# A change to a kernel

A Trainium2 kernel in raw Bass. Each change is traced through the code before it is run; then its result is given, and at the end why.

## The inputs

From the reference program:

~~~python
D_MODEL = 1024
BATCH = 1
SEQ = 256
DEPTH = 2
GRID_W = 64
NA_HEADS = 8
NA_HEAD_DIM = 64
NA_WIDTH = NA_HEADS * NA_HEAD_DIM
NA_WIN_R = 8
NA_WIN_C = 16
DA_HEADS = 4
DA_HEAD_DIM = 64
DA_V_DIM = 2 * DA_HEAD_DIM
DA_WIDTH = DA_HEADS * DA_V_DIM
MIX_WIDTH = NA_WIDTH + DA_WIDTH
IN_COLS = 4 * NA_WIDTH + 4 * DA_WIDTH
Q_BLOCK = 128
T5_BUCKETS = 32
T5_MAX_EXACT = 8
T5_MAX_DIST = 128
NORM_EPS = 1e-6
SUBLN_EPS = 1e-5
N_A_LAYERS = DEPTH // 2
N_B_LAYERS = DEPTH - N_A_LAYERS
POOL_WINDOWS = (2, 4, 8, 16)
N_POOL_GROUPS = len(POOL_WINDOWS)
POOL_GROUP = D_MODEL // N_POOL_GROUPS
HEAD_DIM = 128
N_HEADS = D_MODEL // HEAD_DIM
MOBA_BLOCK = 256
MOBA_TOPK = 3
Q_CHUNK = 64
D_FF = ((8 * D_MODEL // 3 + 255) // 256) * 256
ROPE_THETA = 10000.0
EPS = 1e-6
N_SUBLAYERS = 3
N_MOD = 3 * N_SUBLAYERS
MACARON_WEIGHT = 0.5
_drawn_inputs = setup_inputs
def setup_inputs(seed=0):
    out = dict(first_inputs(seed))
    for name, value in second_inputs(seed + 1).items():
        if name != "x":
            out[name + "_2"] = value
    return out
def setup_inputs(seed=0):
    import zlib
    import numpy as np
    out = dict(_drawn_inputs(seed))
    spreads = {}
    factors = {'norm_g': 5.13,
     'na_rpb': 4.675,
     'subln_g': 8.0,
     'final_g': 4.998,
     'kv_norm_2': 5.571,
     'k_norm_2': 8.0,
     'q_norm_2': 8.0}
    for name, (base, spread) in spreads.items():
        noise = np.random.default_rng([zlib.crc32(name.encode()), seed]).standard_normal(out[name].shape)
        drawn = base * np.exp(spread * noise) if base else spread * noise
        out[name] = __import__('jax').numpy.asarray(drawn.astype(out[name].dtype))
    for name, factor in factors.items():
        out[name] = (out[name] * factor).astype(out[name].dtype)
    return out
~~~

## The kernel

This version passes the check below. Parts that the changes do not touch are left out, as marked.

~~~python
import math
from contextlib import ExitStack
import numpy as np
import concourse.bass as bass
from concourse import mybir
ALU = mybir.AluOpType
ACT = mybir.ActivationFunctionType
AX = mybir.AxisListType
F32 = mybir.dt.float32
F32R = mybir.dt.float32r
P = 128
D = 1024
T = 256
NT = T // P
KC = D // P
# ... lines 16 to 22 left out
NH, DH = 8, 128
# ... lines 24 to 29 left out
N_VEC = 20
QUIET = (("pool", ("up", 0, 1)), ("kv", ("up", 1, 0)))
ADA_RING = 4
ACT_T = {8: 0, 10: 1, **{4 * g + 2: g - 1 for g in range(3, NG)}}
K_MEAN, K_T = {7: 0, 12: 1}, {19: 0, 20: 1}
SUM_STEPS = (5, 7, 9, 11, 12, 14, 15, 18, 22, 29)
POOL_IN = (0, 5, 7, 9, 10, 11, 12, 13, 14, 15)
POOL_UP = (0, *range(5, 2 * NG, 2))
# ... lines 38 to 44 stand in the diff
ADA_BANK = 7
W_IN_ORDER = (2048, 2560, 3072, 0, 512, 1024, 3584, 1536)
IN_GROUPS = (("q", "b"), ("k", "b"), ("v", "b"), ("q", "a"), ("k", "a"), ("v", "a"), ("g", "b"), ("g", "a"))
class Signals:
    def __init__(self, ctx, nc, known):
        self.ctx, self.nc, self.known = ctx, nc, known
        self.sems, self.count, self.seen = {}, {}, {}
    def sem(self, kind):
        if kind not in self.sems:
            self.sems[kind] = self.ctx.enter_context(self.nc.semaphore(kind))
        return self.sems[kind]
    def inc(self, kind, *key):
        self.count[kind] = self.count.get(kind, 0) + 1
        assert (kind, key) not in self.seen, (kind, key)
        self.seen[kind, key] = self.count[kind]
        return self.sem(kind), 1
    def same(self, kind, key, other, other_key):
        self.seen[kind, key] = (other, self.seen[other, other_key])
    def at(self, kind, *key):
        assert not self.known or (kind, key) in self.known, (kind, key)
        value = self.known.get((kind, key), 1)
        if isinstance(value, tuple):
            kind, value = value
        return self.sem(kind), value
# ... lines 69 to 76 left out
    units, first = [], {}
    def column_groups(name, w, groups):
        first[name] = len(units)
# ... lines 80 to 84 left out
        first[name] = len(units)
# ... lines 86 to 89 left out
        column_groups(("up", layer, i), ffn_in[layer, i],
                      [((g * GC, (g + 1) * GC), (DFF + g * GC, DFF + (g + 1) * GC)) for g in range(NG)])
# ... lines 92 to 99 left out
    column_groups("kv", w_kv, [((c, c + 512),) for c in range(0, 2 * D, 512)])
# ... lines 101 to 118 left out
def program(nc, known, x_in, w_in, w_out, ffn_in, ffn_out, pool_w, w_kv, w_q, w_o, ada_w, kv_ada_w,
            norm_cols, ada_b_cols, c_cols, na_bias, t5_bias, lam_rows, sub_cols, qk_rows,
            pool_cols, rope, causal, window_weights, identity, out):
    units, first = weight_units(w_in, w_out, ffn_in, ffn_out, pool_w, w_kv, w_q, w_o)
# ... lines 123 to 143 left out
    for v, half in HALVES:
# ... lines 145 to 159 left out
    with ExitStack() as ctx:
        S = Signals(ctx, nc, known.get("signals", {}))
        job_bank, acc_bank = Banks(known.get("jobs", {})), Banks(known.get("accs", {}))
# ... lines 163 to 171 left out
        hn = sb("hn", [P, NT, D])
# ... lines 173 to 178 left out
        mods = sb("mods", [P, N_VEC, KC])
# ... lines 180 to 189 left out
        trig_w = sb("trig_w", [P, 2, NT, 4, DH // 2])
# ... lines 191 to 209 left out
        kvT = sb("kvT", [P, NH, T])
# ... lines 211 to 216 left out
        with ExitStack() as four:
            q2T = sb("q2T", [P, NH, T], where=four)
            qk = sb("qk", [P, NT, D], where=four)
            rot = sb("rot", [P, NT, D], where=four)
# ... lines 221 to 223 left out
            cross = sb("cross", [P, 512], where=four)
        ps = ctx.enter_context(nc.psum_tensor("ps", [P, 8, 512], F32))
# ... lines 226 to 239 left out
        def bank(b, n=1):
            return ps[:, b:b + n, :].rearrange("p b c -> p (b c)")
        def st(i, n=1):
            return stat[:, i:i + n]
        NORMS = {"a0": (0, None), "a1": (1, None), "f00": (3, (0, 1)), "pool": (4, (3, 4)),
                 "f01": (5, (6, 7)), "kv": (9, (9, 10)), "f10": (6, (11, 12)), "moba": (7, (14, 15)),
                 "f11": (8, (17, 18))}
        pool_units = set()
        for layer in range(DEPTH):
            pool_units |= {first["in", layer] + k for k in POOL_IN}
            pool_units |= {first["out", layer] + k for k in POOL_OUT}
            for i in range(2):
                pool_units |= {first["up", layer, i] + k for k in (*POOL_UP, *POOL_UP_FIRST.get((layer, i), ()))}
                pool_units |= {first["down", layer, i] + k for k in POOL_DOWN}
# ... lines 254 to 260 stand in the diff
        NA_PAIRS = HEADS_NA // 2
        NA_SCORES, NA_PT, NA_OUT = (21, 23, 25, 27), (24, 26, 28, 30), (25, 27, 29, 31)
        GATE_AT = {"b": group_end(6), "a": group_end(7)}
        YT_AT = {29: 0, 31: 1}
        def short_work(layer, s):
# ... lines 266 to 282 left out
        def mb_heads(c):
            return range(4 * c, 4 * c + 4)
# ... lines 285 to 301 left out
        def _(sp):
            sp.dma_start(x[:, 0, :], x_in[0:P, :]).then_inc(x_in_sem[0], 16)
            for u in range(NU):
# ... lines 305 to 315 left out
                if u == 2:
                    for to, src in consts:
                        sp.dma_start(to, src).then_inc(const_in, 16)
# ... lines 319 to 327 left out
            for t in range(NT):
                sp.wait_ge(*S.at("x_ready", "end", t))
# ... lines 330 to 336 left out
        def _(pool):
            pool.memset(minus_half[:], -0.5).then_inc(*S.inc("minus_half_ready"))
            pool.wait_ge(*S.at("minus_half_ready"))
            def rsqrt(at, n, *key):
                pool.wait_ge(*S.at("mean_ready", *key))
                pool.tensor_tensor(st(at, n), st(at, n), minus_half[:, 0:n], ALU.pow).then_inc(
                    *S.inc("rsqrt_ready", *key))
            def low(u):
                if u in pool_units and not (("w_lo_pool", (u,)) in S.seen):
                    pool.wait_ge(*S.at("w_hi_ready", u))
                    for c in range(0, UNIT, LOW_PIECE):
                        piece = slice(c, c + LOW_PIECE)
                        ins = pool.tensor_tensor(w_lo[:, u % RAW, piece], raw[:, u % RAW, piece],
                                                 w_hi[:, u % RING, piece].bitcast(F32), ALU.subtract)
                    ins.then_inc(*S.inc("w_lo_pool", u))
                    S.same("w_lo_ready", (u,), "w_lo_pool", (u,))
            def low_first(u):
                if u in shared_units:
                    pool.wait_ge(*S.at("w_hi_ready", u))
                    for c in range(0, UNIT // 2, LOW_PIECE):
                        piece = slice(c, c + LOW_PIECE)
                        ins = pool.tensor_tensor(w_lo[:, u % RAW, piece], raw[:, u % RAW, piece],
                                                 w_hi[:, u % RING, piece].bitcast(F32), ALU.subtract)
                    ins.then_inc(*S.inc("w_lo_first", u))
            def link(ins):
                n = S.count.get("pool_chain", 0)
                ins.then_inc(*S.inc("pool_chain", n))
                pool.wait_ge(S.sem("pool_chain"), n + 1)
            def rope_keys(g):
                pool.wait_ge(*S.at("kv_copied", g))
                pool.wait_ge(*S.at("trig_ready"))
                for t in range(NT):
                    src = qk[:, t, g * 512:(g + 1) * 512].rearrange("p (h d) -> p h d", d=DH)
                    dst = rot[:, t, g * 512:(g + 1) * 512].rearrange("p (h d) -> p h d", d=DH)
                    half = DH // 2
                    cw1, sw2, cw2, sw1 = (trig_w[:, 1, t, i, :].unsqueeze(1).broadcast_to([P, 4, half])
                                          for i in range(4))
                    x1, x2, o1, o2 = src[:, :, 0:half], src[:, :, half:DH], dst[:, :, 0:half], dst[:, :, half:DH]
                    if t or g:
                        pool.wait_ge(*S.at("roped", "k", g if t else 0, 0 if t else 1))
                    c1, c2 = cross[:, 0:256], cross[:, 256:512]
                    c1, c2 = (c.rearrange("p (h d) -> p h d", h=4) for c in (c1, c2))
# ... lines 379 to 386 left out
                    pool.tensor_tensor(dst, dst, st(48 + 8 * g + 4 * t, 4).unsqueeze(2).broadcast_to([P, 4, DH]),
                                       ALU.mult).then_inc(*S.inc("roped", "k", g, t))
# ... lines 389 to 416 left out
            low(first["pool"])
            low(first["up", 0, 1])
            rsqrt(1, 1, "pool", 1)
            rsqrt(0, 1, "f01", 0)
            low(first["up", 0, 1] + 1)
            low(first["up", 0, 1] + 2)
            rsqrt(1, 1, "f01", 1)
            low_parts(("up", 0, 1))
            low_parts(("down", 0, 1))
            norm("kv", first["kv"] - 1)
            for s in range(16):
                if column_fill(s):
                    low_parts("kv", column_fill(s))
                if s in K_MEAN:
                    rsqrt(48 + 8 * K_MEAN[s], 2 * 4, "k", K_MEAN[s])
                    rope_keys(K_MEAN[s])
            low_parts(("up", 1, 0))
            low_parts(("down", 1, 0))
# ... lines 435 to 450 stand in the diff
        @block.scalar
        def _(act):
            done = [0]
            def fill(upto):
                while done[0] <= min(upto, NU - 1):
                    u = done[0]
                    act.wait_ge(raw_in[u % RAW], raw_value(u))
                    if u >= RING:
                        act.wait_ge(*S.at("unit_used", u - RING))
                    act.activation(w_hi[:, u % RING, :], raw[:, u % RAW, :], ACT.Copy).then_inc(
                        *S.inc("w_hi_ready", u))
                    done[0] += 1
            def norm_stat(name, t, squares=hn):
                act.wait_ge(*S.at("x_ready", name, t))
                act.activation(squares[:, t, :], x[:, t, :], ACT.Square, accum_out=st(t)).then_inc(
                    *S.inc("squares_ready", name, t))
            def norm_scale(name, t, into=hn):
                act.wait_ge(*S.at("rsqrt_ready", name, t))
                act.wait_ge(*S.at("squares_ready", name, t))
                act.activation(into[:, t, :], x[:, t, :], ACT.Copy, scale=st(t)).then_inc(
                    *S.inc("x_hat_ready", name, t))
            def high_part(name, t, half, kind="xT_done"):
# ... lines 473 to 475 left out
                act.activation(hi[:, :, t * P:(t + 1) * P], bank(b).rearrange("p (k c) -> p k c", k=4),
                               ACT.Copy).then_inc(*S.inc("h_hi_ready", name, t, half))
# ... lines 478 to 496 left out
            def norm(name, last, front=norm_front):
# ... lines 498 to 505 left out
                if shift is not None:
                    act.wait_ge(*S.at("mod_ready", NORMS[name][1][1]))
# ... lines 508 to 514 left out
            def copy_pT(into, b, width, *key):
                act.wait_ge(*S.at("pT_done", *key))
                act.activation(into, bank(b)[:, 0:width], ACT.Copy).then_inc(*S.inc("pT_ready", *key))
            def row_copy(name, into=row):
                for half in range(2):
                    b = job_bank["row", name, half]
                    act.wait_ge(*S.at("row_done", name, half))
                    act.activation(into[:, half * 512:half * 512 + 512], bank(b), ACT.Copy).then_inc(
                        *S.inc("row_ready", name, half))
            def exps(s, w, rs, *key):
                for t in range(NT):
                    ins = act.activation(pr1[:, w, t, :], lg1[:, s, t, :], ACT.Exp, bias=st(rs + 2 + t), scale=-1.0,
                                         accum_out=st(rs + t))
# ... lines 528 to 534 left out
            for into, src in first_consts:
                act.dma_start(into, src).then_inc(first_in, 16)
            act.wait_ge(*S.at("minus_half_ready"))
            act.activation(row[:, 0:1], minus_half[:, 0:1], ACT.Exp).then_inc(*S.inc("tables_loaded"))
            def encoder_work(layer, s):
                for what, i in short_work(layer, s):
# ... lines 541 to 562 left out
                    elif what == "na_scores":
                        for h in (2 * i, 2 * i + 1):
                            act.wait_ge(*S.at("row_max_ready", "na", layer, h))
                            load_bias(heads_one.index((layer, "na", h)) + BIASES)
                            exps(h % 2, h % 4, na_stat(h), "na", layer, h)
                    elif what == "da_scores":
                        for m in range(2):
                            act.wait_ge(*S.at("row_max_ready", "da", layer, i, m))
# ... lines 571 to 573 left out
            for layer in range(DEPTH):
# ... lines 575 to 583 left out
                for s in range(32):
                    for g in range(8):
                        if s == group_end(g):
                            what, kind = IN_GROUPS[g]
                            act.wait_ge(*S.at("acc_done", "in", layer, g, 1))
                            b = acc_bank["in", layer, g]
                            both = ps[:, b:b + 2, :]
                            if what in "qk":
                                if g:
                                    act.wait_ge(*S.at("qkT_done", layer, {1: 0, 3: 1, 4: 3}[g], 1))
                                act.activation(qk_stage, both, ACT.Copy).then_inc(*S.inc("qk_staged", layer, g))
                            elif what == "v":
                                act.activation(vv[kind][:], both, ACT.Copy).then_inc(*S.inc("v_ready", layer, kind))
# ... lines 597 to 610 left out
            def final_front(name, t):
                def stat():
                    final_stat(name, t)
                def scaled():
# ... lines 615 to 617 left out
                    act.activation(hn[:, t, :], hn[:, t, :], ACT.Copy, scale=st(2 + t)).then_inc(
# ... lines 619 to 622 left out
            def final_stat(name, t):
                act.wait_ge(*S.at("x_ready", "fin", t))
                if t:
                    act.wait_ge(*S.at("squares_ready", "f00", 0))
                act.activation(squares_of_x, x[:, t, :], ACT.Square, accum_out=st(t)).then_inc(
                    *S.inc("squares_ready", "fin", t))
                act.wait_ge(*S.at("xg_ready", t))
                act.activation(squares_of_xg, hn[:, t, :], ACT.Square, accum_out=st(2 + t)).then_inc(
                    *S.inc("squares_ready", name, t))
            def copy_kT(s):
                if s in K_T:
                    g = K_T[s]
                    for pair in range(2):
# ... lines 636 to 638 left out
                        act.activation(kvT[:, h0:h0 + 2, :].rearrange("p h c -> p (h c)"), bank(b), ACT.Copy).then_inc(
                            *S.inc("kT_ready", g, pair))
            def ffn(layer, i):
                name = ("up", layer, i)
                u0 = first[name]
                def high_act(g):
                    act.wait_ge(*S.at("actT_done", name, g))
                    b = job_bank["actT", name, g]
                    act.activation(a_hi[:, 2 * g:2 * g + 2, :].rearrange("p k c -> p (k c)"), bank(b),
                                   ACT.Copy).then_inc(*S.inc("a_hi_ready", name, g))
                for s in range(4 * NG):
                    for g in range(NG):
                        if s == group_end(g):
                            act.wait_ge(*S.at("acc_done", name, g, 1))
# ... lines 653 to 672 left out
            def pooled_high_half(t, half):
                b = job_bank["mix", t, half]
                act.wait_ge(*S.at("mix_done", t, half))
                act.activation(h_hi[:, 4 * half:4 * half + 4, t * P:(t + 1) * P],
                               bank(b).rearrange("p (k c) -> p k c", k=4), ACT.Copy).then_inc(
# ... lines 678 to 694 left out
            act.wait_ge(*S.at("mod_ready", NORMS["f01"][1][1]))
# ... lines 696 to 704 left out
            for s in range(16):
# ... lines 706 to 709 left out
                for g in [g for g in range(4) if group_end(g) == s]:
                    act.wait_ge(*S.at("acc_done", "kv", g, 1))
                    b = acc_bank["kv", g]
                    into = (qk if g < 2 else kvv)[:, :, (g % 2) * 512:(g % 2) * 512 + 512]
                    act.activation(into, ps[:, b:b + 2, :], ACT.Copy).then_inc(*S.inc("kv_copied", g))
                    if g < 2:
                        act.wait_ge(*S.at("kv_copied", g))
                        for t in range(NT):
                            for h in range(4):
                                hh = slice(g * 512 + h * P, g * 512 + (h + 1) * P)
                                ins = act.activation(rot[:, t, hh], qk[:, t, hh], ACT.Square,
                                                     accum_out=st(48 + 8 * g + 4 * t + h))
                        ins.then_inc(*S.inc("head_squares", "k", g))
                copy_kT(s)
                if s == 13:
                    act.wait_ge(*S.at("mod_ready", 12))
                if s in (13, 15):
                    t = (s - 13) // 2
                    high_halves("f10", t, scale, shift)
            fill(u0 + 11)
# ... lines 730 to 753 stand in the diff
                    ins = act.activation(part, part, ACT.Exp, bias=st(rs + 4 + k), scale=-1.0, accum_out=st(rs + k))
                    if t and k in (1, 3) or k == 3:
                        ins.then_inc(*S.inc("exp_ready", "mb", t, c, k // 2))
            def copy_mb_pT(t, c):
                for j in range(t + 1):
# ... lines 759 to 765 stand in the diff
            norm_stat("moba", 1)
# ... lines 767 to 801 stand in the diff
        @block.vector
        def _(dve):
            done, low_done = [0], [0]
            def link(ins):
                n = S.count.get("dve_chain", 0)
                ins.then_inc(*S.inc("dve_chain", n))
                dve.wait_ge(S.sem("dve_chain"), n + 1)
            def reduce_vector(v, half):
                dve.wait_ge(*S.at("ada_sumT_done", v, half))
                b = job_bank["ada", v, half]
                dve.tensor_reduce(mods[:, v, 4 * half:4 * half + 4], bank(b).rearrange("p (k c) -> p k c", k=4),
                                  AX.X, ALU.add).then_inc(*S.inc("ada_reduced", v, half))
# ... lines 814 to 816 left out
                m = mods[:, v, :]
                link(dve.tensor_tensor(m, m, bcols[:, v, :], ALU.add))
# ... lines 819 to 833 left out
                ins.then_inc(*S.inc("mod_ready", v))
                dve.wait_ge(*S.at("mod_ready", v))
            def ada(j):
# ... lines 837 to 839 left out
                for i in range(2):
                    k = 2 * pair + i
                    src, c = ada_raw[:, j % ADA_RING, i, :], ccol[:, 2, k:k + 1]
# ... lines 843 to 855 left out
            def lows(upto):
                while low_done[0] <= min(upto, NU - 1):
# ... lines 858 to 860 left out
                    elif u not in pool_units:
                        dve.wait_ge(*S.at("w_hi_ready", u))
                        dve.tensor_tensor(w_lo[:, u % RAW, :], raw[:, u % RAW, :], w_hi[:, u % RING, :].bitcast(F32),
                                          ALU.subtract).then_inc(*S.inc("w_lo_dve", u))
                        S.same("w_lo_ready", (u,), "w_lo_dve", (u,))
                    low_done[0] += 1
            def low_second(u):
                if u in shared_units:
                    dve.wait_ge(*S.at("w_hi_ready", u))
                    piece = slice(UNIT // 2, UNIT)
                    dve.tensor_tensor(w_lo[:, u % RAW, piece], raw[:, u % RAW, piece],
                                      w_hi[:, u % RING, piece].bitcast(F32), ALU.subtract).then_inc(
                        *S.inc("w_lo_dve", u))
                    S.same("w_lo_ready", (u,), "w_lo_dve", (u,))
            def fill(upto):
                while done[0] <= min(upto, NU - 1):
                    u = done[0]
                    for v, half in HALVES:
                        if sum_unit.get((v, half), NU) + 4 == u:
                            reduce_vector(v, half)
                    lows(u)
                    for j in ada_at(u):
                        ada(j)
                    done[0] += 1
            def norm_mean(name, t):
                dve.wait_ge(*S.at("squares_ready", name, t))
                dve.tensor_scalar(st(t), st(t), 1.0 / D, EPS, ALU.mult, ALU.add).then_inc(
# ... lines 888 to 900 left out
            def low_part(name, t, half, kind="xT_done"):
# ... lines 902 to 905 left out
                dve.tensor_tensor(lo[:, :, tok], bank(b).rearrange("p (k c) -> p k c", k=4),
                                  hi[:, :, tok].bitcast(F32), ALU.subtract).then_inc(
# ... lines 908 to 925 left out
            def add_update(src, name, gate, gate_row=row):
                def update(t):
                    dve.wait_ge(*S.at("acc_done", src, t))
# ... lines 929 to 933 left out
                    dve.tensor_tensor(x[:, t, :], bank(b, 2), x[:, t, :], ALU.add).then_inc(
                        *S.inc("x_ready", name, t))
                return update
            def loaded(t):
                dve.wait_ge(x_in_sem[t], 16)
                dve.tensor_scalar(st(61), st(61), 1.0, None, ALU.mult).then_inc(*S.inc("x_ready", "a0", t))
                dve.wait_ge(*S.at("x_ready", "a0", t))
            def bias_wait(i):
                dve.wait_ge(bias_in[i % BIASES], 16 * (i // BIASES + 1))
            def logits(s, rs, i, *key):
                b = job_bank[("scores", *key)]
                dve.wait_ge(*S.at("scores_done", *key))
# ... lines 946 to 949 left out
                ins.then_inc(*S.inc("row_max_ready", *key))
# ... lines 951 to 998 left out
            def encoder_work(layer, s):
                for what, h in short_work(layer, s):
# ... lines 1001 to 1029 left out
                    elif what == "diff":
# ... lines 1031 to 1041 left out
                        dve.reciprocal(st(52 + NT * h, NT), st(r0, NT)).then_inc(*S.inc("diff_ready", layer, h))
                    elif what == "na_out":
# ... lines 1044 to 1049 left out
                        dve.tensor_tensor(pair, bank(b)[:, 0:NT * P].rearrange("p (t j d) -> p t j d", t=NT, j=2),
                                          r.unsqueeze(3).broadcast_to([P, NT, 2, DH_NA]), ALU.mult).then_inc(
                            *S.inc("y_ready", "na", layer, h))
                    elif what == "sub_mean":
                        dve.wait_ge(*S.at("sub_squares", layer, HEADS_DA - 1))
                        dve.tensor_scalar(st(44, NT * HEADS_DA), st(44, NT * HEADS_DA), 1.0 / DV_DA, SUB_EPS,
                                          ALU.mult, ALU.add).then_inc(*S.inc("mean_ready", "sub", layer))
# ... lines 1057 to 1060 left out
            for layer in range(DEPTH):
# ... lines 1062 to 1065 left out
                for s in range(32):
                    for kind in "ba":
                        if s == GATE_AT[kind]:
# ... lines 1069 to 1071 left out
                            dve.scalar_tensor_tensor(out=ga[:], in0=ga[:], scalar=1.0, in1=ps[:, b:b + 2, :],
                                                     op0=ALU.add, op1=ALU.mult).then_inc(
# ... lines 1074 to 1086 left out
            def final_update(t):
# ... lines 1088 to 1090 left out
                dve.wait_ge(*S.at("x_ready", "fin", t))
                dve.tensor_tensor(hn[:, t, :], x[:, t, :], row[:], ALU.mult).then_inc(*S.inc("xg_ready", t))
# ... lines 1093 to 1096 left out
                dve.tensor_scalar(st(2 + t), st(2 + t), 1.0 / D, EPS, ALU.mult, ALU.add).then_inc(
                    *S.inc("mean_ready", "f00", t))
                dve.tensor_scalar(x[:, t, :], hn[:, t, :], st(t), None, ALU.mult).then_inc(*S.inc("x_ready", "f00", t))
                dve.wait_ge(*S.at("x_ready", "f00", t))
                dve.wait_ge(*S.at("rsqrt_ready", "f00", t))
                dve.tensor_scalar(st(2 + t), st(2 + t), st(t), None, ALU.mult).then_inc(
                    *S.inc("final_scale_ready", t))
            def ffn(layer, i):
                name = ("up", layer, i)
                u0 = first[name]
                def low_act(g):
# ... lines 1108 to 1110 left out
                    dve.tensor_tensor(a_lo[sl].rearrange("p k c -> p (k c)"), bank(b),
                                      a_hi[sl].rearrange("p k c -> p (k c)").bitcast(F32),
                                      ALU.subtract).then_inc(*S.inc("a_lo_ready", name, g))
# ... lines 1114 to 1140 left out
            def gate01(t):
                dve.wait_ge(*S.at("acc_done", ("pool",), t))
# ... lines 1143 to 1146 left out
            def add01(t):
                dve.wait_ge(*S.at("gated01", t))
                dve.tensor_tensor(x[:, t, :], bank(acc_bank[("pool",), t], 2), x[:, t, :], ALU.add).then_inc(
                    *S.inc("x_ready", "f01", t))
            def modulate_half(t, half):
# ... lines 1152 to 1158 left out
                dve.tensor_tensor(hn[:, t, c], hn[:, t, c], pool_rows[:, 1, c], ALU.add).then_inc(
# ... lines 1160 to 1163 left out
            def pooled_low(t):
                for half in range(2):
# ... lines 1166 to 1168 left out
                    dve.tensor_tensor(h_lo[:, ch, tok], bank(b).rearrange("p (k c) -> p k c", k=4),
                                      h_hi[:, ch, tok].bitcast(F32), ALU.subtract).then_inc(
# ... lines 1171 to 1189 left out
            norm_mean("f01", 1)
            lows(u + 4)
            stage_first("f01", 1, scale, shift)
            low_part("f01", 1, 0)
            low_part("f01", 1, 1)
# ... lines 1195 to 1215 stand in the diff
                    *S.inc("mean_ready", *key))
            u0 = first["kv"]
            norm("kv", u0 - 1, add_update(("down", 0, 1), "kv", ("down", 0, 1)))
            scale10, shift10 = norm_cols_of("f10")
            for s in range(16):
# ... lines 1221 to 1225 left out
                if column_fill(s):
                    fill(u0 + column_fill(s))
                if s in K_MEAN:
                    head_mean(48 + 8 * K_MEAN[s], 8, "k", K_MEAN[s])
                if s == 14:
                    fill(u0 + 10)
            fill(u0 + 11)
            ffn(1, 0)
            q, o = first["q"], first["o"]
            update = add_update(("down", 1, 0), "moba", ("down", 1, 0))
            scale, shift = norm_cols_of("moba")
            assert vec_end[15] <= q - 1
            def q_factor(t, c):
# ... lines 1239 to 1249 stand in the diff
                    b = job_bank["scores", "mb", t, c, k // 2 if t else 0]
                    at = (k % 2 if t else k) * n
                    ins = dve.tensor_tensor_reduce(mb_part(pr2, t, c, k), bank(b)[:, at:at + n],
                                                   mask[:, t * P:t * P + n], q_scale[:, t, h:h + 1], 3.0e38,
                                                   ALU.add, ALU.min, st(rs + 4 + k))
                    if k == 3 or t and k == 1:
                        ins.then_inc(*S.inc("row_max_ready", "mb", t, c, k // 2))
                if t == 0:
                    S.same("row_max_ready", ("mb", t, c, 0), "row_max_ready", ("mb", t, c, 1))
            def mb_out(t, c):
                rs = mb_stat(t, c)
                dve.wait_ge(*S.at("exp_ready", "mb", t, c, 1))
                link(dve.reciprocal(st(rs, 4), st(rs, 4)))
                dve.wait_ge(*S.at("out_done", "mb", t, c))
                b = job_bank["out", "mb", t, c]
                dve.tensor_tensor(hn[:, t, c * 512:c * 512 + 512].rearrange("p (h d) -> p h d", h=4),
                                  bank(b).rearrange("p (h d) -> p h d", h=4),
                                  st(rs, 4).unsqueeze(2).broadcast_to([P, 4, DH]), ALU.mult).then_inc(
                    *S.inc("y_ready", "mb", t, c))
            update(0)
            norm_mean("moba", 0)
            stage_first("moba", 0, scale, shift)
            low_part("moba", 0, 0)
            low_part("moba", 0, 1)
# ... lines 1274 to 1304 stand in the diff
            mb_out(1, 1)
            low_part("o", 1, 1, "yT_done")
            norm("f11", first["up", 1, 1] - 1, add_update(("o",), "f11", "o"))
            ffn(1, 1)
            update = add_update(("down", 1, 1), "end", ("down", 1, 1))
# ... lines 1310 to 1312 left out
        def _(pe):
            uses, last_job = [], {b: None for b in JOB_BANKS}
            def job(kind, key, freed):
                b = next(iter(last_job))
                before = last_job.pop(b)
                if before:
                    pe.wait_ge(*S.at(*before))
                last_job[b] = freed
                job_bank[(kind, *key)] = b
                return b
            def acc_use(key, freed):
                n = len(uses)
                if n >= 2:
                    pe.wait_ge(*S.at(*uses[n - 2]))
                uses.append(freed)
                acc_bank[key] = 2 * (n % 2)
                return 2 * (n % 2)
            def half_step(u, t, nk, k_in_lhs, lhs, banks, start, stop, done=None):
# ... lines 1331 to 1349 left out
                if done:
                    ins.then_inc(*S.inc("acc_done", *done))
# ... lines 1352 to 1368 left out
            def column_product(name, groups, ready, freed, after):
                u0, b = first[name if name in first else name[0]], {}
                for s, (g, t, i) in enumerate(column_steps(groups)):
                    if g not in b:
                        b[g] = acc_use((*name, g), freed(g))
                    if g == 0:
                        lhs_wait(ready(t, (i,)))
                    half_step(u0 + 2 * g + i, t, 4, 4 * i, (h_hi, h_lo), [b[g] + t], i == 0, i == 1,
                              done=(*(name if name[0] != "up" else (name,)), g, t) if i == 1 else None)
                    if t == 1:
                        ada_jobs(u0 + 2 * g + i)
                    after(s)
# ... lines 1381 to 1402 left out
            def h_ready(name):
                return lambda t, halves: [(k, name, t, half) for half in halves for k in ("h_hi_ready", "h_lo_ready")]
            def transpose_half(name, t, half, event, waits=()):
                lhs_wait(waits)
                b = job(event, (name, t, half), ("h_lo_ready", name, t, half))
                src = x_hat01 if name == "f01" else hn
# ... lines 1409 to 1427 left out
            def make_row(name, col, waits=()):
                lhs_wait(waits)
                for half in range(2):
                    b = job("row", (name, half), ("row_ready", name, half))
                    for k in range(4):
                        kk = 4 * half + k
                        ins = pe.transpose(bank(b)[:, k * P:(k + 1) * P], col[:, kk:kk + 1].broadcast_to([P, P]),
                                           ident[:])
                    ins.then_inc(*S.inc("row_done", name, half))
            def encoder_work(layer, s):
                for what, h in short_work(layer, s):
# ... lines 1439 to 1450 left out
                    elif what in ("na_scores", "da_scores"):
# ... lines 1452 to 1456 left out
                        for t in range(NT):
                            for j in range(2):
# ... lines 1459 to 1462 left out
                                if t == NT - 1:
                                    ins.then_inc(*S.inc("scores_done", *keys[j]))
# ... lines 1465 to 1505 left out
            for layer in range(DEPTH):
# ... lines 1507 to 1521 left out
                for s, (i, t) in enumerate(((0, 0), (1, 0), (0, 1), (2, 0), (3, 0), (1, 1), (2, 1), (3, 1))):
# ... lines 1523 to 1525 left out
                    lhs_wait(h_ready(("y", layer))(t, (half,)))
# ... lines 1527 to 1531 left out
            def keys_T(s):
                if s in K_T:
                    g = K_T[s]
                    for t in range(NT):
                        pe.wait_ge(*S.at("roped", "k", g, t))
# ... lines 1537 to 1580 left out
            def pool_product(t, b, groups):
# ... lines 1582 to 1590 left out
                if groups[-1] == 3:
                    ins.then_inc(*S.inc("acc_done", ("pool",), t))
# ... lines 1593 to 1598 left out
            S.same("unit_used", (u,), "acc_done", (("pool",), NT - 1))
            ada_jobs(u)
            ffn(0, 1, "f01", 8, "kv")
            def after_kv(s):
                if s == 2:
                    norm_T("kv", 1)
                keys_T(s)
                if s in (13, 15):
                    norm_T("f10", (s - 13) // 2, "kv")
            column_product(("kv",), 4, h_ready("kv"), lambda g: ("kv_copied", g), after_kv)
            ffn(1, 0, "f10", 13, "moba")
            def queries_T(t, c):
                pe.wait_ge(*S.at("roped", "q", t, c))
                b = job("q2T", (t, c), ("q2T_ready", t, c))
# ... lines 1613 to 1629 stand in the diff
                    b = job("pT", ("mb", t, c, j), ("pT_ready", "mb", t, c, j))
                    for i in range(4):
                        at = j * 512 + i * P
                        ins = pe.transpose(bank(b)[:, i * P:(i + 1) * P], pr2[:, c, at:at + P], ident[:])
                    ins.then_inc(*S.inc("pT_done", "mb", t, c, j))
            def mb_out(t, c):
                pe.wait_ge(*S.at("kv_copied", 3))
                b = job("out", ("mb", t, c), ("y_ready", "mb", t, c))
                for k, h in enumerate(mb_heads(c)):
                    if k in (0, 2 * t):
                        pe.wait_ge(*S.at("pT_ready", "mb", t, c, k // 2))
                    for block_ in range(t + 1):
                        at = (k * (t + 1) + block_) * P
                        ins = pe.matmul(bank(b)[:, k * P:(k + 1) * P], pT2[:, c, at:at + P],
                                        kvv[:, block_, h * P:(h + 1) * P], start=(block_ == 0), stop=(block_ == t))
                ins.then_inc(*S.inc("out_done", "mb", t, c))
            def mb_yT(t, c):
                transpose_half("o", t, c, "yT_done", [("y_ready", "mb", t, c)])
# ... lines 1648 to 1686 stand in the diff
            o_half(1, 1)
            o_half(2, 1)
            del last_job[ADA_BANK]
            norm_T("f11", 0)
            o_half(3, 1)
            ffn(1, 1, "f11", 19, "end")
        return {"signals": S.seen, "jobs": job_bank.given, "accs": acc_bank.given}
# ... lines 1694 to 1766 left out
~~~

## The check

Each version is built for the chip and then run in the instruction-level simulator with its race detector on. The run must end, and the outputs must be finite and agree with the reference within bounds. A version can fail by a data race, a semaphore race, a deadlock, NaN or inf, wrong values, a read of memory that it has not written, or a refusal by the build. The simulator fills memory that was never written with NaN and refuses most reads of bytes that still belong to an earlier tile.

## Change 1, to the kernel above

~~~diff
--- before.py
+++ after.py
@@ -38,7 +38,7 @@
 POOL_UP_FIRST = {(0, 0): (1, 2), (0, 1): (1, 2)}
 POOL_KV = (0, 3)
 POOL_OUT = (0, 1)
-POOL_Q = (0, 2, 3)
+POOL_Q = (0,)
 POOL_O = (0, 1, 2)
 POOL_DOWN = (1, 3, 5, 7)
 JOB_BANKS = (4, 5, 6)
@@ -254,7 +254,7 @@
         pool_units -= {first["up", 1, 0]}
         pool_units |= {first["kv"] + k for k in POOL_KV} | {first["q"] + k for k in POOL_Q} | {first["pool"]}
         pool_units |= {first["o"] + k for k in POOL_O}
-        shared_units = {first["in", 1] + 1, first["kv"] + 1, first["up", 1, 1] + 1}
+        shared_units = {first["in", 1] + 1, first["kv"] + 1, first["up", 1, 1] + 1, first["q"] + 1, first["q"] + 3}
         assert not pool_units & shared_units
         Q_K_T = {6: 0, 8: 1, 17: 3, 20: 4}
         DA_SCORES, DA_DIFF, DA_PT, DA_OUT = (10, 13, 16, 19), (12, 15, 18, 21), (14, 17, 20, 23), (15, 18, 21, 24)
@@ -435,16 +435,16 @@
             q, o = first["q"], first["o"]
             rsqrt(0, 1, "moba", 0)
             low(q)
-            low(q + 2)
+            low_first(q + 1)
             rsqrt(1, 1, "moba", 1)
-            low(q + 3)
+            low_first(q + 3)
             rsqrt(48, 4, "q", 0, 0)
+            low(o)
             rsqrt(52, 4, "q", 0, 1)
-            low(o)
             rsqrt(56, 4, "q", 1, 0)
             low(o + 1)
+            low(o + 2)
             rsqrt(60, 4, "q", 1, 1)
-            low(o + 2)
             norm("f11", first["up", 1, 1] - 1)
             low_parts(("up", 1, 1))
             low_parts(("down", 1, 1))
@@ -730,24 +730,18 @@
             ffn(1, 0)
             q, o = first["q"], first["o"]
             scale, shift = norm_cols_of("moba")
-            def q_copy(t, c):
+            def q_square(t, c):
                 act.wait_ge(*S.at("acc_done", "q", c, t))
-                act.activation(qk[:, t, c * 512:c * 512 + 512], bank(acc_bank["q", c] + t), ACT.Copy).then_inc(
-                    *S.inc("q_copied", c, t))
-            def q_squares(t, c):
-                act.wait_ge(*S.at("q_copied", c, t))
-                for k, h in enumerate(mb_heads(c)):
-                    ins = act.activation(hn[:, t, h * P:(h + 1) * P], qk[:, t, h * P:(h + 1) * P], ACT.Square,
-                                         accum_out=st(48 + 8 * t + 4 * c + k))
-                ins.then_inc(*S.inc("head_squares", "q", t, c))
+                act.activation(hn[:, t, c * 512:c * 512 + 512], bank(acc_bank["q", c] + t), ACT.Square).then_inc(
+                    *S.inc("q_squared", t, c))
             def copy_q2T(t, c):
                 b = job_bank["q2T", t, c]
                 act.wait_ge(*S.at("q2T_done", t, c))
                 act.activation(q2T[:, 4 * c:4 * c + 4, t * P:(t + 1) * P], bank(b).rearrange("p (h c) -> p h c", h=4),
                                ACT.Copy).then_inc(*S.inc("q2T_ready", t, c))
-            def mb_exps(t, c):
+            def mb_exps(t, c, heads=range(4)):
                 rs = mb_stat(t, c)
-                for k in range(4):
+                for k in heads:
                     if t == 0 and k == 0 or t and k in (0, 2):
                         act.wait_ge(*S.at("row_max_ready", "mb", t, c, k // 2))
                     part = mb_part(pr2, t, c, k)
@@ -759,7 +753,7 @@
                     copy_pT(pT2[:, c, j * 512:j * 512 + 512], job_bank["pT", "mb", t, c, j], 512, "mb", t, c, j)
             norm_stat("moba", 0)
             norm_scale("moba", 0)
-            fill(q)
+            fill(q + 1)
             act.wait_ge(*S.at("mod_ready", NORMS["moba"][1][1]))
             high_halves("moba", 0, scale, shift)
             fill(q + 2)
@@ -767,35 +761,33 @@
             act.dma_start(mask[:], causal).then_inc(mask_in, 16)
             fill(q + 3)
             norm_scale("moba", 1)
-            q_copy(0, 0)
-            q_squares(0, 0)
+            q_square(0, 0)
             high_halves("moba", 1, scale, shift)
-            q_copy(0, 1)
+            q_square(0, 1)
             copy_q2T(0, 0)
-            q_squares(0, 1)
             fill(o)
+            q_square(1, 0)
+            fill(o + 1)
             mb_exps(0, 0)
-            q_copy(1, 0)
             copy_q2T(0, 1)
-            q_squares(1, 0)
+            fill(o + 2)
             copy_mb_pT(0, 0)
-            fill(o + 1)
-            mb_exps(0, 1)
-            q_copy(1, 1)
             copy_q2T(1, 0)
+            q_square(1, 1)
+            mb_exps(0, 1, (0, 1))
             high_part("o", 0, 0, "yT_done")
+            mb_exps(0, 1, (2, 3))
+            fill(o + 3)
+            mb_exps(1, 0, (0, 1))
             copy_mb_pT(0, 1)
-            fill(o + 2)
-            mb_exps(1, 0)
-            q_squares(1, 1)
+            mb_exps(1, 0, (2, 3))
             copy_q2T(1, 1)
+            copy_mb_pT(1, 0)
             high_part("o", 0, 1, "yT_done")
-            fill(o + 3)
-            copy_mb_pT(1, 0)
             mb_exps(1, 1)
-            row_copy("o")
             copy_mb_pT(1, 1)
             high_part("o", 1, 0, "yT_done")
+            row_copy("o")
             high_part("o", 1, 1, "yT_done")
             norm("f11", first["up", 1, 1] - 1)
             ffn(1, 1)
@@ -1195,21 +1187,37 @@
             rotary_factors()
             fill(u + 3)
             ffn(0, 1)
+            def rope_views(t, c):
+                src = bank(acc_bank["q", c] + t).rearrange("p (h d) -> p h d", d=DH)
+                dst = rot[:, t, c * 512:c * 512 + 512].rearrange("p (h d) -> p h d", d=DH)
+                half = DH // 2
+                factors = [trig_w[:, 0, t, i, :].unsqueeze(1).broadcast_to([P, 4, half]) for i in range(4)]
+                crosses = [cross[:, i * 256:i * 256 + 256].rearrange("p (h d) -> p h d", h=4) for i in range(2)]
+                return src[:, :, 0:half], src[:, :, half:DH], dst[:, :, 0:half], dst[:, :, half:DH], factors, crosses
+            def rope_cross(t, c, i):
+                x1, x2, o1, o2, (cw1, sw2, cw2, sw1), crosses = rope_views(t, c)
+                dve.wait_ge(*S.at("q_squared", t, c))
+                dve.tensor_tensor(crosses[i], x2 if i else x1, sw2 if i else sw1, ALU.mult).then_inc(
+                    *S.inc("crossed", t, c, i))
+            def rope_rest(t, c):
+                x1, x2, o1, o2, (cw1, sw2, cw2, sw1), (c1, c2) = rope_views(t, c)
+                for i in range(2):
+                    dve.wait_ge(*S.at("crossed", t, c, i))
+                dve.tensor_tensor(x1, x1, cw1, ALU.mult)
+                link(dve.tensor_tensor(x2, x2, cw2, ALU.mult))
+                dve.tensor_tensor(o1, x1, c2, ALU.subtract)
+                dve.tensor_tensor(o2, x2, c1, ALU.add).then_inc(*S.inc("roped", "q", t, c))
+                dve.wait_ge(*S.at("roped", "q", t, c))
             def rope_queries(t, c):
-                dve.wait_ge(*S.at("q_copied", c, t))
-                cols_ = slice(c * 512, c * 512 + 512)
-                src, dst = (a[:, t, cols_].rearrange("p (h d) -> p h d", d=DH) for a in (qk, rot))
-                half = DH // 2
-                cw1, sw2, cw2, sw1 = (trig_w[:, 0, t, i, :].unsqueeze(1).broadcast_to([P, 4, half]) for i in range(4))
-                x1, x2, o1, o2 = src[:, :, 0:half], src[:, :, half:DH], dst[:, :, 0:half], dst[:, :, half:DH]
-                c1, c2 = (cross[:, i * 256:i * 256 + 256].rearrange("p (h d) -> p h d", h=4) for i in range(2))
-                dve.tensor_tensor(o1, x1, cw1, ALU.mult)
-                dve.tensor_tensor(o2, x2, cw2, ALU.mult)
-                dve.tensor_tensor(c1, x1, sw1, ALU.mult)
-                link(dve.tensor_tensor(c2, x2, sw2, ALU.mult))
-                dve.tensor_tensor(o2, o2, c1, ALU.add)
-                dve.tensor_tensor(o1, o1, c2, ALU.subtract).then_inc(*S.inc("roped", "q", t, c))
-                dve.wait_ge(*S.at("roped", "q", t, c))
+                rope_cross(t, c, 0)
+                rope_cross(t, c, 1)
+                rope_rest(t, c)
+            def query_mean(t, c):
+                at = 48 + 8 * t + 4 * c
+                dve.wait_ge(*S.at("q_squared", t, c))
+                dve.tensor_reduce(st(at, 4), hn[:, t, c * 512:c * 512 + 512].rearrange("p (h d) -> p h d", d=DH),
+                                  AX.X, ALU.add).then_inc(*S.inc("head_squares", "q", t, c))
+                head_mean(at, 4, "q", t, c)
             def head_mean(at, n, *key):
                 dve.wait_ge(*S.at("head_squares", *key))
                 dve.tensor_scalar(st(at, n), st(at, n), 1.0 / DH, EPS, ALU.mult, ALU.add).then_inc(
@@ -1239,11 +1247,12 @@
                 at = 48 + 8 * t + 4 * c
                 dve.wait_ge(*S.at("rsqrt_ready", "q", t, c))
                 link(dve.tensor_scalar(q_scale[:, t, 4 * c:4 * c + 4], st(at, 4), -DH ** -0.5, None, ALU.mult))
-            def mb_logits(t, c):
+            def mb_logits(t, c, heads=range(4)):
                 rs = mb_stat(t, c)
                 if t:
                     dve.wait_ge(*S.at("pT_done", "mb", 0, c, 0))
-                for k, h in enumerate(mb_heads(c)):
+                for k in heads:
+                    h = 4 * c + k
                     if k % (4 - 2 * t) == 0:
                         dve.wait_ge(*S.at("scores_done", "mb", t, c, k // 2 if t else 0))
                     n = P * (t + 1)
@@ -1274,31 +1283,34 @@
             update(1)
             fill(q + 1)
             norm_mean("moba", 1)
-            rope_queries(0, 0)
-            head_mean(48, 4, "q", 0, 0)
+            fill(q + 3)
             stage_first("moba", 1, scale, shift)
+            rope_cross(0, 0, 0)
             low_part("moba", 1, 0)
+            rope_cross(0, 0, 1)
             low_part("moba", 1, 1)
-            fill(q + 3)
+            rope_rest(0, 0)
+            query_mean(0, 0)
+            rope_queries(0, 1)
             q_factor(0, 0)
-            rope_queries(0, 1)
-            head_mean(52, 4, "q", 0, 1)
             dve.wait_ge(mask_in, 16)
             mb_logits(0, 0)
+            query_mean(0, 1)
+            rope_queries(1, 0)
+            query_mean(1, 0)
             q_factor(0, 1)
-            rope_queries(1, 0)
-            head_mean(56, 4, "q", 1, 0)
             mb_logits(0, 1)
+            mb_out(0, 0)
             q_factor(1, 0)
-            mb_out(0, 0)
+            mb_logits(1, 0, (0, 1))
             low_part("o", 0, 0, "yT_done")
+            mb_logits(1, 0, (2, 3))
             rope_queries(1, 1)
+            query_mean(1, 1)
+            fill(o + 3)
             mb_out(0, 1)
-            mb_logits(1, 0)
-            head_mean(60, 4, "q", 1, 1)
             low_part("o", 0, 1, "yT_done")
             q_factor(1, 1)
-            fill(o + 3)
             mb_logits(1, 1)
             mb_out(1, 0)
             low_part("o", 1, 0, "yT_done")
@@ -1613,17 +1625,16 @@
                 for k, h in enumerate(mb_heads(c)):
                     ins = pe.transpose(bank(b)[:, k * P:(k + 1) * P], rot[:, t, h * P:(h + 1) * P], ident[:])
                 ins.then_inc(*S.inc("q2T_done", t, c))
-            def mb_scores(t, c):
+            def mb_scores(t, c, j=0):
                 pe.wait_ge(*S.at("q2T_ready", t, c))
                 pe.wait_ge(*S.at("kT_ready", c, 1))
                 n, each = P * (t + 1), 4 - 2 * t
-                for j in range(t + 1):
-                    b = job("scores", ("mb", t, c, j), ("row_max_ready", "mb", t, c, j if t else 1))
-                    for k in range(each):
-                        h = 4 * c + each * j + k
-                        ins = pe.matmul(bank(b)[:, k * n:(k + 1) * n], q2T[:, h, t * P:(t + 1) * P], kvT[:, h, 0:n],
-                                        start=True, stop=True)
-                    ins.then_inc(*S.inc("scores_done", "mb", t, c, j))
+                b = job("scores", ("mb", t, c, j), ("row_max_ready", "mb", t, c, j if t else 1))
+                for k in range(each):
+                    h = 4 * c + each * j + k
+                    ins = pe.matmul(bank(b)[:, k * n:(k + 1) * n], q2T[:, h, t * P:(t + 1) * P], kvT[:, h, 0:n],
+                                    start=True, stop=True)
+                ins.then_inc(*S.inc("scores_done", "mb", t, c, j))
             def mb_pT(t, c):
                 for j in range(t + 1):
                     pe.wait_ge(*S.at("exp_ready", "mb", t, c, j if t else 1))
@@ -1648,39 +1659,42 @@
             def after_q(s):
                 if s == 2:
                     norm_T("moba", 1)
-                if s == 3:
+                if s == 4:
                     queries_T(0, 0)
-                if s == 4:
+                if s == 5:
                     mb_scores(0, 0)
-                if s == 5:
+                if s == 6:
                     queries_T(0, 1)
-                if s == 6:
-                    mb_scores(0, 1)
-                    mb_pT(0, 0)
             last_job[ADA_BANK] = ("ada_used", N_ADA - 2 * HALF_SLOTS - 1)
-            column_product(("q",), 2, h_ready("moba"), lambda g: ("q_copied", g, 1), after_q)
-            b_o = [acc_use((("o",), t), ("x_ready", "f11", t)) for t in range(NT)]
+            column_product(("q",), 2, h_ready("moba"), lambda g: ("roped", "q", 1, g), after_q)
+            b_o = {}
             def o_half(i, t):
+                if t not in b_o:
+                    b_o[t] = acc_use((("o",), t), ("x_ready", "f11", t))
                 lhs_wait(h_ready("o")(t, (i // 2,)))
                 row_pair_half(("o",), 4, i, t, (h_hi, h_lo), b_o)
+            mb_scores(0, 1)
+            mb_pT(0, 0)
+            queries_T(1, 0)
             mb_out(0, 0)
-            queries_T(1, 0)
+            mb_scores(1, 0, 0)
+            mb_yT(0, 0)
+            mb_scores(1, 0, 1)
+            o_half(0, 0)
             mb_pT(0, 1)
-            mb_yT(0, 0)
-            mb_scores(1, 0)
+            o_half(1, 0)
             mb_out(0, 1)
-            o_half(0, 0)
             queries_T(1, 1)
+            mb_pT(1, 0)
             mb_yT(0, 1)
-            o_half(1, 0)
-            mb_scores(1, 1)
-            mb_pT(1, 0)
+            mb_scores(1, 1, 0)
+            mb_scores(1, 1, 1)
             o_half(2, 0)
             mb_out(1, 0)
-            make_row("o", mods[:, 16, :], [("mod_ready", 16)])
             mb_pT(1, 1)
             o_half(3, 0)
             mb_yT(1, 0)
+            make_row("o", mods[:, 16, :], [("mod_ready", 16)])
             mb_out(1, 1)
             o_half(0, 1)
             mb_yT(1, 1)
~~~

### Trace

1. Hunks in diff order.
 - `POOL_Q` becomes `(0,)`; `q+1` and `q+3` join `shared_units`. This touches `w_lo` slots and `w_lo_first`/`w_lo_dve`.
 - Pool: `low_first(q+1)` and `low_first(q+3)` replace `low(q+2)` and `low(q+3)`; the `low(o..)` calls move around the `rsqrt` calls.
 - ACT: `q_copy`/`q_squares` become `q_square` (PSUM to `hn`, new semaphore `q_squared`); `mb_exps` takes `heads`; the main sequence is reordered.
 - DVE: `rope_cross`/`rope_rest` work in the q accumulator banks (new semaphore `crossed`); `query_mean` increments `head_squares`; `mb_logits` takes `heads`; reordering.
 - PE: `mb_scores` takes `j`; q banks are freed by `("roped","q",1,g)`; `b_o` becomes a lazy dict; reordering.

2. Weight units. `q+0` is Pool's, `q+1` and `q+3` are shared, `q+2` falls to DVE through `elif u not in pool_units`. The assert `not pool_units & shared_units` holds. Pool writes columns `0..UNIT//2` and DVE `slice(UNIT // 2, UNIT)`, which are disjoint. `low_first` runs once per new unit, so the uniqueness assert in `inc` holds. The PE wait for a shared unit and the dispatch in `lows` are left out. They already serve three shared units, but those lines are not printed.

3. Rotation arithmetic. The old form was o1 = x1·cw1 − x2·sw2 and o2 = x2·cw2 + x1·sw1. Now `crosses[0]` = x1·sw1 and `crosses[1]` = x2·sw2; `rope_rest` scales x1 and x2 in place, then o1 = x1 − c2 and o2 = x2 + c1. These are equal. Could the in-place scaling precede a cross? `rope_rest` waits on `crossed` for i = 0 and 1 first. The x1 product carries no increment, but `link` on the x2 product follows it. The Trainium skill's PSUM page calls the VectorE queue strict FIFO, so the wait on the later product covers the earlier one.

4. Operand legality. Each product has one PSUM input and one SBUF input, and the subtract and add likewise. The same page allows one tensor input from PSUM and 4-byte writes; `ps` is F32. `q_square` reads PSUM on ACT, which is allowed.

5. PSUM sharing between ACT and DVE. For (t,c) both touch bank `acc_bank["q", c] + t`. `rope_cross` waits `q_squared` for that (t,c), so the in-place write cannot precede ACT's read. PE may be writing another bank then: `half_step` targets `[b[g] + t]`.

6. Freeing the q banks. `uses[n-2]` for the o accumulator t=0 is `("roped","q",1,0)`. DVE ropes (0,0), (0,1), (1,0), (1,1), so that event covers both banks of group 0, and ACT's squares precede through `q_squared`. For t=1, `("roped","q",1,1)` covers group 1. The order of `acc_use` calls is still q0, q1, o0, o1. `b_o` as a dict answers `b_o[t]` like the list; the body of `row_pair_half` is left out, and each key exists before its call.

7. `hn` and `stat`. `q_square(0,0)` overwrites x_hat of `moba` t=0 after `acc_done q 0 0`, which follows the PE transposes of t=0. t=1 is alike. `query_mean(0,0)` sums 128 columns per head into `st(48,4)` before `mb_out(0,0)` overwrites `hn[:,0,0:512]`; `head_mean` waits for that reduction. The four results are st 48, 52, 56 and 60, the addresses that Pool's `rsqrt` calls use.

8. Does `head_squares` with two incrementing engines race? ACT's increments for "k" are 1 and 2 and DVE's for "q" are 3 to 6 in trace order. DVE has already waited for 2 in `head_mean(..., "k", 1)` before it issues the third. No wait can be met by a wrong increment.

9. PE job banks. Bank 7 is appended to the job dict, giving four that rotate. Naming them by last user, with X the oldest: `moba` 1 takes X and m00; q2T(0,0) takes m01; scores(0,0) takes 7; q2T(0,1) takes X; scores(0,1) takes m00; pT(0,0) takes m01; q2T(1,0) takes 7; out(0,0) takes X; scores(1,0,0) takes m00, freed by `row_max_ready mb 0 1`; yT(0,0) takes m01, freed by pT(0,0); scores(1,0,1) takes 7, freed by q2T(1,0). Then pT(0,1) takes X, freed by y(0,0), and out(0,1) takes m00, freed by row_max(1,0,0).

10. Deadlock, first part. PE at s=4 waits `roped q 0 0`. DVE needs `fill(q+3)` first; ACT runs its `fill(q+3)` before `norm_scale("moba", 1)`, so that does not wait on DVE's later work. Could DVE's earlier `fill(q+3)` meet an ada buffer that only the q product frees? Bank 7 serves as a job bank throughout this stretch, so ada products should not be needed there; `ada_at` is left out. At s=5 `mb_scores(0,0)` waits `q2T_ready(0,0)`, after ACT's `q_square(0,1)`. The old order had the same dependence one step earlier, so `acc_done q 1 0` has been issued. s=6 waits `roped q 0 1`, before `mb_logits(0,0)` on DVE.

11. Middle. ACT: `q_square(1,0)`, `mb_exps(0,0)`, q2T(0,1), pT(0,0), q2T(1,0), `q_square(1,1)`. DVE: logits(0,0), rope(1,0), q_factor(0,1), logits(0,1), out(0,0). Pool reaches `rsqrt` q 0 1 after `low(o)`, whose `w_hi_ready` comes from an ACT fill ahead of `mb_exps(0,0)`. PE's scores(1,0,0) needs q2T(1,0) and row_max(0,1); neither depends on it. DVE's logits(1,0,(0,1)) then precede `low_part("o",0,0)`, which needs only yT(0,0) and ACT's high part after exps(0,1,(0,1)). scores(1,0,1) is issued before `o_half(0,0)`, so logits(1,0,(2,3)) complete.

12. Last part. ACT's pT(0,1) follows exps(1,0,(0,1)), fed by step 11. PE's out(0,1), q2T(1,1), pT(1,0) and yT(0,1) then scores(1,1) match ACT's order of q2T(1,1), pT(1,0), high o 0 1. `make_row` moves after yT(1,0), and `row_copy` after `high_part("o",1,0)`; PE does not wait for the row before out(1,1). At `del last_job[ADA_BANK]`, `o_half(2,1)` has waited for `h_lo_ready o 1 1`, which follows the last job.

13. Split halves. `mb_logits(1,0,…)` overwrites `pr2` slot 0 after `pT_done mb 0 0 0` in both calls. k=1 and k=3 increment row_max, k=0 and k=2 wait in the exps. t=0 logits are called whole, so `S.same` runs once per c. The t=0 exps (2,3) follow on ACT the call that waited. `mb_stat` is left out; logits(1,0) now precede out(0,1), which matters if those two share columns.

14. `cross` and `rot`. Each `rope_rest` ends by waiting `roped`, so the next cross write follows the reads. Pool's key use of `cross` and `rot` ended before PE's key transposes, ahead of the q product.

15. Weighing. The riskiest new access is the in-place DVE write into the q bank; `dve.wait_ge(*S.at("q_squared", t, c))` orders it after ACT, and freeing on `("roped","q",1,g)` orders PE's reuse after it. No cycle or unordered pair appears in the printed lines. What remains open is in the left-out shared-unit waits, `ada_at` and `mb_stat`. The forecast is a pass.

Verdict before the run: it passes the check (chance of passing: 82 in 100).

### Result

The version passed the check. It also gave the right result on a Trainium2 chip.

## Why change 1 passed

A near version failed with a data race:

~~~text
PsumBankConflict: PSUM bank conflict (core 0): DVE READ(ps) and the earlier Activation READ(ps) both use PSUM bank 2, partitions 0-31, and nothing orders them: the earlier instruction is Activation instruction #550 and engine DVE is only synchronized with Activation instructions through #549.
Prior Instruction I-2575 : ACT Activation wait:S[acc_done]>=119 out=[dt.float32@hn_set:[[2048, 128], [1, 512]]] in=[dt.float32@ps_set+1024:[[4096, 128], [1, 512]], 0, 1, 0] func=ActivationFunctionType.Square  update:S[q_squared]++1
[cut]
~~~

From that version to this one:

~~~diff
--- before.py
+++ after.py
@@ -1197,10 +1197,9 @@
             def rope_cross(t, c, i):
                 x1, x2, o1, o2, (cw1, sw2, cw2, sw1), crosses = rope_views(t, c)
-                dve.wait_ge(*S.at("acc_done", "q", c, t))
+                dve.wait_ge(*S.at("q_squared", t, c))
                 dve.tensor_tensor(crosses[i], x2 if i else x1, sw2 if i else sw1, ALU.mult).then_inc(
                     *S.inc("crossed", t, c, i))
             def rope_rest(t, c):
                 x1, x2, o1, o2, (cw1, sw2, cw2, sw1), (c1, c2) = rope_views(t, c)
-                dve.wait_ge(*S.at("q_squared", t, c))
                 for i in range(2):
                     dve.wait_ge(*S.at("crossed", t, c, i))
~~~

Under the old order `q_copy` drained the accumulator into SBUF, and DVE rotated `qk`. Now ACT squares bank `acc_bank["q", c] + t` directly, and DVE reads the same bank for the crosses. The easiest break is those two engines being in one bank together, even though both only read.

`rope_cross` opens with `dve.wait_ge(*S.at("q_squared", t, c))`. ACT attaches that increment to its Square, so DVE enters the bank only after ACT has finished there.

The near version waited there on `("acc_done", "q", c, t)`, which only shows that PE is done. `q_squared` came later, in `rope_rest`, so the in-place products were ordered but the cross reads were not. Its message shows the result: "DVE READ(ps) and the earlier Activation READ(ps) both use PSUM bank 2", against I-2575, a Square that updates `q_squared`. Its output starts at the base of `hn_set`, so it is `q_square(0, 0)`. DVE's instruction is not named; it is likely `rope_cross(0, 0, 0)`.

The rule comes from the message and from the PSUM page of the Trainium skill: two engines may not use one bank and quadrant at once, "reads against reads included". The near version on a chip: not run. This version's chip result is given as right.

The trace in hindsight. Step 5 decided it, by quoting the `q_squared` wait in `rope_cross`. Steps 5 and 15 tie that wait to the in-place write, though. In the near version the write was still ordered, by the wait in `rope_rest`, and what collided was a read against a read, which the trace never names.

Recounted: stat columns 48, 52, 56 and 60, `head_squares` values 3 to 6, and the job-bank rotation over four banks all agree with the code.

Steps 2, 10 and 13 rested on left-out lines: the shared-unit dispatch, `ada_at` with the guess that no ada product is needed, and `mb_stat`. The passing run settles those doubts for this kernel.

To carry over. When a change makes a second engine read a PSUM bank directly, check that its first access, even a read, waits on the other engine's completion and not only on the matmul that filled the bank.
